# A change to a kernel

A Trainium2 kernel in raw Bass. Each change is traced through the code before it is run; then its result is given, and at the end why.

## The inputs

From the reference program:

~~~python
D_MODEL = 1024
BATCH = 1
SEQ = 256
DEPTH = 1
RET_HEADS = 8
RET_DK = 64
RET_DV = 128
RET_CHUNK = 128
ROPE_BASE = 10000.0
SB_HEADS = 8
SB_DH = 64
SB_BLOCK = 128
PEER_HEADS = 8
N_KEYS = 128
N_EXPERTS = N_KEYS * N_KEYS
PEER_TOPK = 16
PEER_DKEY = 256
PEER_CHUNK = 128
EPS = 1e-6
RET_QK = RET_HEADS * RET_DK
RET_V = RET_HEADS * RET_DV
SB_W = SB_HEADS * SB_DH
IN_SIZES = (RET_QK, RET_QK, RET_V, RET_V, SB_W, SB_W, SB_W, D_MODEL, D_MODEL)
IN_WIDTH = sum(IN_SIZES)
DEPTH_2 = 2
CHUNK = 64
N_MIXERS = 2
N_A_LAYERS = (DEPTH_2 + 1) // 2
N_B_LAYERS = DEPTH_2 // 2
SGU_CHUNK = 2 * CHUNK
SGU_HALF = D_MODEL
SGU_GROUPS = 16
SGU_GROUP_DIM = SGU_HALF // SGU_GROUPS
RWKV_HEAD_DIM = 64
RWKV_HEADS = D_MODEL // RWKV_HEAD_DIM
DECAY_LORA = 64
AAA_LORA = 64
GATE_LORA = 160
GN_EPS = 64e-5
N_SHIFT_MIX = 6
FFN_DIM = 2816
CONV_WIDTH = 3
RMS_EPS = 1e-6
_drawn_inputs = setup_inputs
def setup_inputs(seed=0):
    out = dict(first_inputs(seed))
    for name, value in second_inputs(seed + 1).items():
        if name != "x":
            out[name + "_2"] = value
    return out
def setup_inputs(seed=0):
    import zlib
    import numpy as np
    out = dict(_drawn_inputs(seed))
    spreads = {}
    factors = {'ret_k_norm': 2.995,
     'ret_group_norm': 2.78,
     'sb_q_norm': 3.978,
     'sb_k_norm': 4.257,
     'sgu_b_in_2': 3.666,
     'sgu_g_v_2': 5.213,
     'rwkv_w1_2': 8.0,
     'rwkv_w2_2': 8.0,
     'rwkv_a0_2': 3.331,
     'rwkv_a1_2': 8.0,
     'rwkv_a2_2': 8.0,
     'rwkv_k_k_2': 3.266,
     'rwkv_ln_w_2': 3.01,
     'rwkv_ln_b_2': 7.784,
     'ffn_conv_b_2': 3.216}
    for name, (base, spread) in spreads.items():
        noise = np.random.default_rng([zlib.crc32(name.encode()), seed]).standard_normal(out[name].shape)
        drawn = base * np.exp(spread * noise) if base else spread * noise
        out[name] = __import__('jax').numpy.asarray(drawn.astype(out[name].dtype))
    for name, factor in factors.items():
        out[name] = (out[name] * factor).astype(out[name].dtype)
    return out
~~~

## The kernel

This version passes the check below. Parts that the changes do not touch are left out, as marked.

~~~python
import numpy as np
import concourse.bass as bass
from concourse import mybir
P = 128
D = 1024
KT = D // P
SEQ = 256
TC = SEQ // P
HEADS = 8
DK = 64
DV = 128
N_KEYS = 128
# ... lines 13 to 16 left out
RCH = 64
NRC = SEQ // RCH
PAIRS = 8
# ... lines 20 to 30 left out
RQ, RK, RV, SQ, SK, SV, RG, GA, GB = 0, 512, 1024, 2048, 2560, 3072, 3584, 4608, 5632
# ... lines 32 to 51 left out
RAW_SLOTS = 5
# ... lines 53 to 55 left out
UNIT_AT = {}
_at = 0
for _n, _w in UNIT_PARTS:
    UNIT_AT[_n] = _at
    _at += _w
N_UNITS = _at
# ... lines 62 to 64 left out
IN_RING = {}
# ... lines 66 to 68 left out
SLOT_OF = [n % RAW_SLOTS if n < UNIT_AT["LORA1"] else (n - UNIT_AT["LORA1"]) % RAW_SLOTS for n in range(N_UNITS)]
# ... lines 70 to 72 left out
SPARSE = 64
DENSE = SEQ - SPARSE
PARTS = P // SPARSE
PICKED = SLOTS // PARTS
# ... lines 77 to 95 left out
class Steps:
    def __init__(self, eng, sem):
        self.eng, self.sem, self.n = eng, sem, 0
    def mark(self, ins):
        ins.then_inc(self.sem, 1)
        self.n += 1
    def sync(self):
        self.eng.wait_ge(self.sem, self.n)
# ... lines 104 to 106 left out
def build(nc, d_x, d_const, d_param, d_rows, d_ring, d_k12, d_u, d_v, d_up, d_down, d_brow, d_final, d_out, upto=99):
    plan = BankPlan()
    sems = {}
    def S(name):
        if name not in sems:
            sems[name] = nc.alloc_semaphore(name)
        return sems[name]
# ... lines 114 to 130 left out
    X = keep("X", [TC, D])
    XN = keep("XN", [TC, D])
    XN_AT = at - TC * D
    XT = keep("XT", [KT, SEQ])
    XT_AT = at - KT * SEQ
# ... lines 136 to 138 left out
    stat = keep("stat", [512])
    EXTRA_AT = at
# ... lines 141 to 153 left out
    def C(name):
        a, w = CONST_AT[name]
        return const[:, a:a + w]
# ... lines 157 to 284 left out
    mx_gate = view("mx_gate", XN_AT, [KT, SEQ])
# ... lines 286 to 289 left out
    rT, kT, kkT = (r_k_a[:, i, :, :] for i in range(3))
    sgT, aaT, gT = unit("sgT", 9), unit("aaT", 6), unit("gT", 7)
# ... lines 292 to 294 left out
    ssT, kfT, rateT = unit("ssT", 8), kT, bonusT
    clT = view("clT", DECAY_AT, [KT, SEQ])
    starts = view("starts", BROW_AT, [KT * SEQ])
    decT = clT
    incT = view("incT", XT_AT, [KT, SEQ])
    one_less_ka = stat[:, 360:360 + KT]
    lora = view("lora", EXTRA_AT, [4, SEQ])
# ... lines 302 to 313 left out
    m_ex, m_y, m_x2, m_y2, m_x4, m_y4 = ([by_head(f"{n}{e}", w[i]) for e, w in enumerate(lane_at)] for i, n in enumerate(("m_ex", "m_y", "m_x2", "m_y2", "m_x4", "m_y4")))
# ... lines 315 to 328 left out
    late_shifts = [by_head(f"shift{c}", w) for c, w in ((1, XT_AT + 1536), (2, SG_AT + 1536), (3, MASKS_AT))]
    assert MASKS_AT + 512 <= CONST_W
    shift = [vst[:, 0, :, :]] + [t[:, :, :] for t in late_shifts]
    dec_end = stat[:, 256:256 + 32].rearrange("p (m c) -> p m c", m=PAIRS)
# ... lines 333 to 338 stand in the diff
        return lambda r, p: t[r, p, :]
    def part_of(t, i):
        return lambda r, p: t[r, p, i, :]
    def hi_tile(h):
        late = {UNIT_AT["WO"] + 1: unit_hi[1], UNIT_AT["WO"] + 2: unit_hi[0], UNIT_AT["WO"] + 3: last_hi}
        return late.get(SPLIT_UNITS[h], unit_hi[h % HI_SLOTS])
    banks = nc.alloc_psum_tensor("bank", [P, 8 * 512], F32)
# ... lines 346 to 351 left out
    drained = [S(f"bank{b}_drained") for b in range(8)]
    raw_loaded = [S(f"raw{i}_loaded") for i in range(RAW_SLOTS)]
    release = {}
# ... lines 355 to 361 stand in the diff
        b, _, fills = plan.at[name]
        eng.wait_ge(filled[b], fills)
        return PS[b]
    def wait_drained(eng, name):
        b, k, _ = plan.at[name]
        eng.wait_ge(drained[b], k + 1)
    def drain(name, ins):
        ins.then_inc(drained[plan.at[name][0]], 1)
    def norm_ss(i, c, j):
        return stat[:, 4 * i + 2 * c + j:4 * i + 2 * c + j + 1]
    def norm_sd(i, c):
        return stat[:, 28 + 2 * i + c:29 + 2 * i + c]
    def norm_rs(i, c):
        return stat[:, 42 + 2 * i + c:43 + 2 * i + c]
    def eps_of_token(c):
        return stat[:, 488 + c:489 + c]
    def wait_rs(eng, i):
        eng.wait_ge(S("rs_ready"), 2 * i + 2)
# ... lines 380 to 387 left out
    def wait_x(eng, i, c, j):
        if i == 0:
            eng.wait_ge(S(f"x{c}_loaded"), 16)
        elif i % 2:
            wait_drained(eng, ({1: "wo", 3: "so", 5: "wo2"}[i], j, c))
        else:
            eng.wait_ge(S("experts_added" if i == 2 else "ffn_added"), {2: 0, 4: 0, 6: 4}[i] + 2 * c + j + 1)
# ... lines 395 to 401 left out
    def wait_x_hi(eng, i, b, k=None):
        n = 4 if i in split_by_token else 2
        turn = turn_order.get(i, range(4)).index(b)
        eng.wait_ge(S("x_hi_ready"), split_before[i] + n * turn + (n if k is None else k % n + 1))
    def wait_x_lo(eng, i, b):
        if i in (1, 2):
            eng.wait_ge(S("x_lo_ready"), 4 * i - 3 + b)
        else:
            wait_drained(eng, ("xt", i, b))
# ... lines 411 to 417 left out
    with nc.Block() as block:
        @block.tensor
        def _(pe):
            mm = nc.tensor.matmul
            def fill(name, fills=1):
                b, k, _ = plan.take(name, fills)
                if k:
                    pe.wait_ge(drained[b], k)
                return PS[b]
            def full(name, ins):
                ins.then_inc(filled[plan.at[name][0]], 1)
            def release_when_filled(n, name):
                b, _, fills = plan.at[name]
                release[n] = (filled[b], fills)
# ... lines 432 to 461 left out
            def rows_first(name, n, x_hi_, x_lo_, i, groups):
                outs = [fill((name, 0, c)) for c in range(TC)]
# ... lines 464 to 500 left out
            def rows(name, n, j, x_hi_, x_lo_, halves=2, arrived=None, tokens_last=False, between=None):
                outs = [fill((name, j, c)) for c in range(TC)]
# ... lines 503 to 557 left out
            def first_cols(name, n, x_hi_, x_lo_, i):
                units = [parts(n + b, KT) for b in range(2)]
                outs = [fill((name, b)) for b in range(2)]
# ... lines 561 to 825 left out
            for place in whole_tile[0:3]:
                output(N_KEYS // ROWS_RING - 1, ROWS_RING - 1, [place], last=True).then_inc(S("first_rows_summed"), 1)
# ... lines 828 to 973 left out
            def second_products(b):
                outs = [fill((name, b)) for name in ("w2", "a2")]
# ... lines 976 to 983 left out
            wait_loaded(pe, UNIT_AT["LORA2"])
# ... lines 985 to 988 left out
            release_when_filled(UNIT_AT["LORA2"], ("a2", 3))
            for b in range(4):
# ... lines 991 to 994 left out
                if b == 0:
                    pe.wait_ge(S("masks_loaded"), 16)
                    for n in range(4):
                        pe.wait_ge(S("kk_sq_ready"), n + 1)
                        o = fill(("kn", n))
# ... lines 1000 to 1014 stand in the diff
            for j in range(2):
# ... lines 1016 to 1032 stand in the diff
                    for par in range(2):
                        r = head(par)
                        start = first and (closed or i == 0)
                        ends[par] = mm(o[r, i * width:(i + 1) * width], lhs(r, p), rhs(r, p), start=start, stop=last, skip_group_check=not closed)
                return ends
            def products(name, lhs, rhs):
                full_by_heads(name, add_products(fill(name, 2), lhs, rhs))
            def wide_products(name, lhs, rhs):
                for b in range(2):
                    full_by_heads(name + (b,), add_products(fill(name + (b,), 2), lhs, rhs, range(4 * b, 4 * b + 4), 2 * DK))
            ident_of = lambda r, p: ident[r, r]
            r_and_a = lambda c: lambda r, p: r_k_a[r, 0:3:2, p, c * RCH:(c + 1) * RCH]
            a_of, r_of, b_of, k_of = (lambda c, t=t: of_chunk(t, c) for t in (kkT, rT, aaT, kfT))
# ... lines 1046 to 1100 left out
            def step_rhs(c):
# ... lines 1102 to 1104 left out
                ends = add_products(o, ak_of(c), v_of(c), closed=False, last=c == 0)
                if c:
                    made(c - 1, "ds")
                    ends = add_products(o, a_of(c), by_pair(st[c % 2]), closed=False, first=False)
# ... lines 1109 to 1112 left out
            def step_add(c):
                made(c, "kt", "bt")
                o = fill(("ds", c), 2)
                add_products(o, kt_of(c), v_of(c), closed=False, last=False)
                made(c, "u")
                full_by_heads(("ds", c), add_products(o, bt_of(c), by_pair(u8), closed=False, first=False))
            def step_out_state(c):
                add_products(fill(("y_", c), 2), r_of(c), by_pair(st[c % 2]), closed=False, last=False)
            def step_out(c, state=True):
                if c == 0:
                    fill(("y_", c), 2)
                elif state:
                    step_out_state(c)
                o = PS[plan.at[("y_", c)][0]]
                add_products(o, rk_of(c), v_of(c), closed=False, first=c == 0, last=False)
                made(c, "u")
                full_by_heads(("y_", c), add_products(o, rb_of(c), by_pair(u8), closed=False, first=False))
            pe.wait_ge(S("chunks_ready"), 1)
            plan.hold([])
# ... lines 1132 to 1137 stand in the diff
            by_token(1)
            for c in first:
                fourths(c, c)
            for c in first:
# ... lines 1142 to 1148 left out
            for c in first:
                blocks_of_32(c, c)
            k_with_both(2)
            for c in first:
# ... lines 1153 to 1158 stand in the diff
            x_of_chunk(c)
            pe.wait_ge(S("vst_loaded"), 16 * 8)
            step_rhs(0)
            by_token(2)
# ... lines 1163 to 1187 left out
            def turned(th):
# ... lines 1189 to 1191 left out
                for b in range(2):
                    o = fill(("yt", th, b), 2)
                    ends = [None, None]
# ... lines 1195 to 1235 left out
        def _(sp):
            def load(n, free=False, after=None):
                if BEFORE[n] is not None and not free:
                    wait_released(sp, BEFORE[n])
                raw, src = unit_raw[SLOT_OF[n]], d_ring[IN_RING[n]]
                if n == UNIT_AT["LORA1"]:
                    for i in range(2):
                        sp.dma_start(lora1[:, 0, :, i, :], src[:, 512 * i:512 * i + 512].rearrange("p (k n) -> p k n", k=KT)).then_inc(raw_loaded[SLOT_OF[n]], 16)
# ... lines 1244 to 1249 stand in the diff
                            wait_filled(sp, after[i])
                        w = slice(512 * i, 512 * i + 512)
                        sp.dma_start(raw[:, w], src[:, w]).then_inc(raw_loaded[SLOT_OF[n]], 16)
                else:
                    sp.dma_start(raw[:, :], src).then_inc(raw_loaded[SLOT_OF[n]], 16)
# ... lines 1255 to 1257 left out
            sp.dma_start(unit_raw[0][:, 1024:], d_ring[IN_RING[0]][:, 1024:]).then_inc(raw_loaded[0], 16)
# ... lines 1259 to 1265 left out
            last = {1: UNIT_AT["BRET"], 2: UNIT_AT["WQ"]}.get(upto, UNIT_AT["SV"])
# ... lines 1267 to 1351 left out
            if upto >= 7:
# ... lines 1353 to 1364 left out
                for c in range(NRC):
                    for par in range(2):
                        src = vtok[RCH * (c % 2):RCH * (c % 2) + RCH, c // 2, :].rearrange("p (m q v) -> p m q v", m=PAIRS, q=2)[:, :, par, :]
                        sp.dma_start(vst[RCH * par:RCH * par + RCH, c, :, :], src).then_inc(S("vst_loaded"), 16)
# ... lines 1369 to 1393 left out
        def _(act):
# ... lines 1395 to 1412 left out
            def rs_row_copied(i):
                o = wait_filled(act, ("rs_row", i))
                drain(("rs_row", i), A(rs_row, o[:, 0:SEQ], ACT.Copy))
# ... lines 1416 to 1422 left out
            def norm_split(i, gain, banks=range(4)):
                hi = xu_hi if i in (1, 3, 5) else x_hi
                for b in banks:
                    o = wait_filled(act, ("xt", i, b))
                    for k, w, part in turned_parts(i, b, o):
                        A(hi[:, k, w], part, ACT.Copy, scale=col(gain, k)).then_inc(S("x_hi_ready"), 1)
            made = [0]
            def units_ahead(last):
                while made[0] <= last:
# ... lines 1432 to 1439 left out
                    A(hi_tile(h)[:, :], unit_raw[SLOT_OF[n]][:, :], ACT.Copy).then_inc(S("unit_hi_ready"), 1)
            def copy(name, dst, scale=1.0):
                o = wait_filled(act, name)
                drain(name, A(dst, o[:, :], ACT.Copy, scale=scale))
# ... lines 1444 to 1449 left out
            A(unit_hi[0][:, 1024:], unit_raw[0][:, 1024:], ACT.Copy).then_inc(S("unit_hi_ready"), 1)
# ... lines 1451 to 1457 left out
            def gated(j):
                for c in range(TC):
                    o = wait_filled(act, ("proj", j, c))
                    drain(("proj", j, c), A(proj[:, c, j * 512:(j + 1) * 512], o[:, :], ACT.Silu if j < 9 else ACT.Sigmoid, scale=norm_rs(0, c)))
            def rows_squared(p):
                for n in range(2):
# ... lines 1464 to 1466 left out
                    for c in range(TC):
                        at_ = 400 + 2 * h + c
                        A(ret_junk[:, 2 * n + c, :], o[:, c * DV:(c + 1) * DV], ACT.Square, accum_out=stat[:, at_:at_ + 1]).then_inc(S("ret_squared"), 1)
                act.wait_ge(S("ret_squared"), 4 * p + 4)
                w = slice(416 + 4 * p, 420 + 4 * p)
                A(stat[:, w], stat[:, 400 + 4 * p:404 + 4 * p], ACT.Sqrt, scale=1.0 / DV, bias=eps).then_inc(S("ret_sd"), 1)
            def retention_hi(b):
                hi_of(("rt", b), ret_hi[:, 2 * b:2 * b + 2, :], ("ret_group_norm", 2 * b))
            for j in range(N_WIN):
# ... lines 1476 to 1504 left out
                if upto >= 2 and j in (0, 1, 4, 5):
                    act.wait_ge(S("qk_ms"), s + 1)
                    for c in range(TC):
                        a, z = 16 * s + HEADS * c, 16 * s + HEADS * (c + 1)
                        A(stat[:, 128 + a:128 + z], stat[:, 64 + a:64 + z], ACT.Sqrt, scale=1.0 / DK, bias=eps_of_token(c)).then_inc(S("qk_sd"), 1)
# ... lines 1510 to 1546 left out
            def rows_hi_of(i, q):
                act.wait_ge(S(f"u{q}_loaded"), i * 16 + 16)
                A(rows_hi[q % 2][:, :], rows_raw[q][:, :], ACT.Copy).then_inc(S("u_hi_ready"), 1)
# ... lines 1550 to 1558 left out
            def hidden_lo_part(t, q):
                act.wait_ge(S("hidden_filled"), t + 1)
                A(hidden_lo[:, :], PS[q % 4][:, 0:SEQ], ACT.Copy).then_inc(S("hidden_lo_ready"), 1)
# ... lines 1562 to 1582 left out
            def half_round(i, first=False):
                for q in range(ROWS_RING):
# ... lines 1585 to 1590 left out
                    A(rows_hi[q % 2][:, :], rows_raw[q][:, :], ACT.Copy).then_inc(S("u_hi_ready"), 1)
# ... lines 1592 to 1600 left out
            def activations_hi(t, p):
                A(a_hi[p % 2][:, :, :], table[:, bass.ds(t, 2), 0:DENSE], ACT.Copy).then_inc(S("a_hi_ready"), 1)
                A(a_lo[p % 2][:, :, DENSE:], table[:, bass.ds(t, 2), P:DENSE], ACT.Copy).then_inc(S("a_hi_ready"), 1)
            def output_round(i, first=False, last=False):
                for q in range(ROWS_RING):
# ... lines 1606 to 1611 left out
                    A(rows_hi[q % 2][:, :], rows_raw[q][:, :], ACT.Copy).then_inc(S("v_hi_ready"), 1)
# ... lines 1613 to 1654 left out
            for c in range(TC):
                A(sq_junk[:, c, :], vv[:, c, :], ACT.Square, accum_out=stat[:, 432 + c:433 + c]).then_inc(S("vv_ss"), 1)
            act.wait_ge(S("ms_ready"), 1)
            A(stat[:, 434:436], stat[:, 434:436], ACT.Sqrt).then_inc(S("sd_ready"), 1)
            units_ahead(UNIT_AT["SU"] + 3)
            def u_gelu(b):
# ... lines 1661 to 1663 left out
                drain(("su", b), t)
# ... lines 1665 to 1667 left out
            for b in range(4):
# ... lines 1669 to 1673 left out
                A(y_hi[:, 2 * b:2 * b + 2, :], PS[plan.at[("sp", b)][0]][:, :], ACT.Copy).then_inc(S("y_hi_ready"), 1)
# ... lines 1675 to 1678 left out
            def feed_forward(l):
# ... lines 1680 to 1682 left out
                def hi_up(n, s, turn, half=None):
                    for v in range(2) if half is None else (half,):
                        act.wait_ge(S(f"up{s}{v}_loaded"), turn + (before[s] + 16))
                        A(whole(up_hi[s][v]), whole(up_raw[l][s][v]), ACT.Copy).then_inc(S(f"up_hi{v}_ready"), 1)
                def hi_down(n, s, turn):
                    act.wait_ge(S(f"down{s}_loaded"), turn + (before[s] + 16))
                    A(whole(down_hi[s]), whole(down_raw[s]), ACT.Copy).then_inc(S("down_hi_ready"), 1)
                def block_(n, s, first):
                    if not first:
                        act.wait_ge(S("h_raw_ready"), n + (base_ - 1))
                    for j in range(4):
                        act.wait_ge(S("up_filled"), n * 4 + (4 * base_ + j + 1))
                        A(acc[:, s, j, :], PS[j][:, 0:SEQ], ACT.Copy).then_inc(S("tap2_ready"), 1)
# ... lines 1696 to 1701 left out
                    A(whole(h_hi[s]), whole(h_raw[s]), ACT.Copy).then_inc(S("h_hi_ready"), 1)
# ... lines 1703 to 1733 left out
            for b in range(4):
                o = wait_filled(act, ("xt", 4, b))
                A(XT[:, 2 * b:2 * b + 2, :], o[:, :].rearrange("p (m t) -> p m t", m=2), ACT.Copy).then_inc(S("xt_copied"), 1)
            def mix_hi_of(name):
                _, x, _ = mixes[MIX.index(name)]
                for k in range(KT):
                    act.wait_ge(S("mix_ready"), KT * MIX.index(name) + k + 1)
                    A(splits[name][0][:, k, :], x[:, k, :], ACT.Copy, scale=col("norm_mix1", k)).then_inc(S("mx_hi_ready"), 1)
# ... lines 1742 to 1745 left out
            drain(("lora1",), A(lora[64:128, 0, :], o[64:128, 0:SEQ], ACT.Copy))
            units_ahead(UNIT_AT["K"] + 2)
            for b in range(4):
# ... lines 1749 to 1753 left out
                for name, dst, bias in (("w2", sgT, "w0"), ("a2", aaT, "a0")):
# ... lines 1755 to 1757 left out
                    drain((name, b), t)
# ... lines 1759 to 1777 left out
            g1 = unit_raw[SLOT_OF[UNIT_AT["GATE1"]]]
            for k in range(KT):
                w = g1[:, k * 160:(k + 1) * 160]
                t = A(w, w, ACT.Copy, scale=col("norm_mix1", k))
# ... lines 1782 to 1791 left out
            units_ahead(UNIT_AT["V"])
            copy(("r", 2), rT[:, 4:6, :])
            units_ahead(UNIT_AT["V"] + 1)
            copy(("r", 3), rT[:, 6:8, :])
# ... lines 1796 to 1803 stand in the diff
            A(sgT[:, :, :], sgT[:, :, :], ACT.Exp, scale=DECAY_SCALE).then_inc(S("exp_ready"), 1)
            A(decT[:, :, :], clT[:, :, :], ACT.Exp, scale=DECAY_SCALE).then_inc(S("exp_ready"), 1)
            units_ahead(UNIT_AT["V"] + 3)
            for j in range(2):
                for c in range(TC):
                    copy(("v", j, c), vtok[:, c, j * 512:(j + 1) * 512])
            act.wait_ge(S("bonus_ready"), 1)
# ... lines 1811 to 1818 stand in the diff
                    copy((name, c), dst(c))
            lane = lambda c: c % 3
            of = lambda t: lambda c: t[lane(c)][:, :, :]
            kept = lambda t: lambda c: t[c][:, :, :]
            def out_rows(c):
                copy(("y_", c), ys[:, c, :, :])
            def eighths(cs):
                copies(cs, "y8", lambda c: rb_x[c][:, :, 1, :])
            def by_token(c):
                copies([c], "bt", kept(btok))
                copies([c], "kt", kept(ktok))
            def bonus_sums(th):
# ... lines 1831 to 1834 left out
                drain(("bo", th), t)
            by_token(0)
            copies(first, "x2", of(m_x2))
            by_token(1)
            copies(first, "x4", of(m_x4))
            eighths(first)
            copies(first, "mT", of(m_y2))
            copies(first, "nT", of(m_x4))
            for th in range(TC):
                bonus_sums(th)
            last = range(NRC - 1, NRC)
            by_token(2)
            copies(last, "x2", of(m_x2))
            copies(last, "x4", of(m_x4))
            eighths(last)
# ... lines 1850 to 1863 stand in the diff
            units_ahead(UNIT_AT["WO"] + 3)
            def yg_hi_of(th):
                for b in range(2):
                    act.wait_ge(S("yg_ready"), 2 * th + b + 1)
                    o = PS[plan.at[("yt", th, b)][0]]
                    A(yg_hi[:, 4 * b:4 * b + 4, th * P:(th + 1) * P], o[:, :].rearrange("p (j t) -> p j t", j=4), ACT.Copy).then_inc(S("yg_hi_ready"), 1)
            yg_hi_of(0)
            rows_deviation(2)
# ... lines 1872 to 1874 left out
            rows_deviation(NRC - 1)
# ... lines 1876 to 1881 left out
        def _(ve):
# ... lines 1883 to 1932 left out
            def lo_of(name, dst, hi, gain=None):
                o = wait_filled(ve, name)
                ve.wait_ge(S("turned_hi"), hi_made[name])
                for m in range(2):
                    src = o[:, m * SEQ:(m + 1) * SEQ]
# ... lines 1938 to 1942 left out
                drain(name, t)
            def norm_split(i, gain, x_lo_, banks=None):
                hi = xu_hi if i in (1, 3, 5) else x_hi
                for b in banks or turn_order.get(i, range(4)):
# ... lines 1947 to 1952 left out
                    else:
                        drain(("xt", i, b), t)
            def copy(name, dst):
                o = wait_filled(ve, name)
                drain(name, V.tensor_copy(dst, o[:, :]))
            def add_rows(name):
                def add(c, j):
                    o = wait_filled(ve, (name, j, c))
                    x = X[:, c, j * 512:(j + 1) * 512]
                    drain((name, j, c), V.tensor_tensor(x, o[:, :], x, ALU.add))
# ... lines 1963 to 1973 left out
            def head_norm(s):
# ... lines 1975 to 1987 left out
                if s >= 2:
                    for c in range(TC):
                        drain(("proj", j, c), V.tensor_tensor(y[c], x[c], gain, ALU.mult))
# ... lines 1991 to 2010 left out
                for c in range(TC):
                    drain(("proj", j, c), V.tensor_tensor(y[c][:, :, second], part(c, 1), x[c][:, :, second], ALU.add))
# ... lines 2013 to 2018 left out
            def decayed(h):
# ... lines 2020 to 2023 left out
                drain(("rs", h), V.tensor_tensor(PT[:, h % 2, SEQ:384], o[:, SEQ:384], decay[:, h, 0:P], ALU.mult))
            def stick_logits(half):
                if half:
                    ve.wait_ge(S("stick_w_ready"), half)
                for h in range(4):
# ... lines 2029 to 2032 left out
                    drain(("zs", 4 * half + h), V.tensor_scalar(Z[:, h, P:2 * P], o[:, P:2 * P], DK ** -0.5, None, ALU.mult))
# ... lines 2034 to 2040 left out
            def stick_weights(half):
                for h in range(4):
                    o = wait_filled(ve, ("cum", 4 * half + h))
                    drain(("cum", 4 * half + h), V.tensor_tensor(Z[:, h, :], Z[:, h, :], o[:, 0:384], ALU.subtract))
                wait_drained(ve, ("cum", 4 * half + 3))
                V.tensor_copy(stat[:, 480:481], C("ones")[:, 0:1]).then_inc(S("stick_log_ready"), 1)
# ... lines 2047 to 2058 left out
            def scaled_and_gated(p):
                ve.wait_ge(S("ret_sd"), p + 1)
                step(V.reciprocal(stat[:, 448 + 4 * p:452 + 4 * p], stat[:, 416 + 4 * p:420 + 4 * p]))
                for h in (2 * p, 2 * p + 1):
# ... lines 2063 to 2068 left out
                    drain(("ry", h), t)
# ... lines 2070 to 2101 left out
            for j in range(2):
                for c in range(TC):
                    wait_drained(ve, ("proj", 9 + j, c))
                    o = wait_filled(ve, ("ya", j, c))
                    drain(("ya", j, c), V.tensor_tensor(half_rows(c, j), o[:, :], gates(GA, c, j), ALU.mult))
            for j in range(2):
                for c in range(TC):
# ... lines 2109 to 2112 left out
                    drain(("yb", j, c), V.tensor_tensor(half_rows(c, j), o[:, :], half_rows(c, j), ALU.add))
# ... lines 2114 to 2126 left out
            for b in range(4):
# ... lines 2128 to 2133 left out
                drain(("xt", 1, b), t)
# ... lines 2135 to 2195 left out
            for c in range(TC):
# ... lines 2197 to 2200 left out
                V.tensor_tensor(g4, g4, bc(stat[:, 464:472].unsqueeze(2), [HEADS, TOPK]), ALU.mult).then_inc(S("pick_ready"), 1)
            ve.wait_ge(S("pick_ready"), TC)
            for part in range(PARTS):
                of, slots = slice(part * SPARSE, (part + 1) * SPARSE), slice(part * PICKED, (part + 1) * PICKED)
# ... lines 2205 to 2209 left out
            for part in range(PARTS):
                of, slots = slice(part * SPARSE, (part + 1) * SPARSE), slice(part * PICKED, (part + 1) * PICKED)
                step.mark(V.tensor_copy(picked_gate[of, :], pick[P - SPARSE:P, 2, 1, slots]))
            V.tensor_scalar(picked_place[:, :], picked_h, float(SPARSE), picked_lane, ALU.mult, ALU.add).then_inc(S("pick_ready"), 1)
            for c in range(TC):
# ... lines 2215 to 2217 left out
                drain(("pk", c), V.tensor_copy(pickT[2][:, c * P:(c + 1) * P], o[:, 2 * P:3 * P]))
# ... lines 2219 to 2222 left out
            step(V.tensor_copy(ones_bank[:, :], bc(C("ones")[:, 0:1], [512])))
            def one_hots(n):
                V.tensor_tensor(onehot1[:, :, :], bc(iota_bank[:, 0:N_KEYS].unsqueeze(1), [4, N_KEYS]),
                                bc(pickT[0][:, bass.ds(n * 4, 4)].unsqueeze(2), [4, N_KEYS]), ALU.is_equal)
                of = lambda j, q: pickT[j][:, bass.ds(n * 4 + q, 1)]
# ... lines 2228 to 2295 left out
            def add_rows_of_experts(c, h):
                last = c == TC - 1 and h == 1
                ve.wait_ge(*((S("rows_used"), N_KEYS) if last else (S("first_rows_summed"), 2 * c + h + 1)))
# ... lines 2299 to 2305 left out
            def add_open_banks(sem, turn, ready, count):
                def add(c, h):
                    last = c == TC - 1 and h == 1
                    ve.wait_ge(*((S(ready), count) if last else (S("first_rows_summed"), 3 * turn + 2 * c + h + 1)))
# ... lines 2310 to 2325 left out
            def rows_biased(j):
                for c in range(TC):
                    o = wait_filled(ve, ("sv", j, c))
                    drain(("sv", j, c), V.scalar_tensor_tensor(vv[:, c, j * 512:(j + 1) * 512], o[:, :], norm_rs(2, c), b_v[:, j * 512:(j + 1) * 512], ALU.mult, ALU.add))
            rows_biased(0)
            for b in range(4):
# ... lines 2332 to 2334 left out
                drain(("xt", 2, b), t)
# ... lines 2336 to 2338 left out
            V.tensor_tensor(ws[:, :, :], unit_raw[SLOT_OF[UNIT_AT["WS"]]][:, :].rearrange("p (g t) -> p g t", g=16), bc(C("up_to").unsqueeze(1), [16, P]), ALU.mult).then_inc(S("ws_ready"), 1)
            ve.wait_ge(S("vv_ss"), 2)
            V.tensor_scalar(stat[:, 434:436], stat[:, 432:434], 1.0 / D, EPS, ALU.mult, ALU.add).then_inc(S("ms_ready"), 1)
            ve.wait_ge(S("sd_ready"), 1)
            step(V.reciprocal(stat[:, 436:438], stat[:, 434:436]))
            for c in range(TC):
                V.tensor_scalar(vv[:, c, :], vv[:, c, :], stat[:, 436 + c:437 + c], None, ALU.mult).then_inc(S("vv_ready"), 1)
            def y_lo_of(b):
                ve.wait_ge(S("y_hi_ready"), b + 1)
                drain(("sp", b), V.tensor_tensor(y_lo[:, 2 * b:2 * b + 2, :], PS[plan.at[("sp", b)][0]][:, :],
# ... lines 2349 to 2439 left out
            mixed("V")
            for b in range(4):
                ve.wait_ge(S("mix_ready"), KT * len(mixes))
# ... lines 2443 to 2449 stand in the diff
            ve.wait_ge(S("cl_ready"), 1)
            V.tensor_tensor(sgT[:, :, :], clT[:, :, :], sgT[:, :, :], ALU.subtract).then_inc(S("cl_before_ready"), 1)
            by_bank = lambda b: wait_filled(ve, ("kn", b))[:, :].rearrange("p (m t) -> p m t", m=2)
# ... lines 2453 to 2456 left out
            V.tensor_tensor(kfT[:, :, :], kT[:, :, :], rateT[:, :, :], ALU.mult).then_inc(S("kf_ready"), 1)
# ... lines 2458 to 2461 left out
            for b in range(4):
                step.mark(V.tensor_tensor(by_bank(b), two(kkT, b), by_bank(b), ALU.mult))
            step.sync()
            ve.wait_ge(S("exp_ready"), 3)
            for b in range(4):
                step.mark(V.scalar_tensor_tensor(two(kkT, b), by_bank(b), -1.0, two(sgT, b), ALU.mult, ALU.mult))
            step.sync()
            for b in range(4):
                step.mark(V.tensor_tensor(by_bank(b), two(aaT, b), by_bank(b), ALU.mult))
# ... lines 2471 to 2485 stand in the diff
                o = wait_filled(ve, (name, c))
                drain((name, c), V.tensor_copy(dst[:, :, :], eight(o)))
            def step_state(c):
# ... lines 2489 to 2491 left out
                drain(("ds", c), V.tensor_tensor(st[(c + 1) % 2][:, :, :], o, bc(dec_end[:, :, c:c + 1], [PAIRS, DK]), ALU.mult))
            each = lambda a, c: stat[:, a + PAIRS * c:a + PAIRS * (c + 1)]
# ... lines 2494 to 2496 left out
                V.tensor_scalar(each(64, c), each(64, c), 1.0 / DK, None, ALU.mult).then_inc(S("rows_mean_ready"), 1)
# ... lines 2498 to 2501 left out
            def rows_squares(c):
                rows_variance(c, (S("rows_squared"), c + 1))
            def rows_scaled(c):
                ve.wait_ge(S("sd_ready"), c + 3)
                step(V.reciprocal(each(96, c), each(128, c)))
                ve.wait_ge(S("rows_shift_ready"), (3, 1, 2, 4)[c])
                if c < NRC - 1:
                    ve.wait_ge(S("rows_weighted"), c + 1)
                y = ys[:, c, :, :]
                if c == NRC - 1:
                    o = eight(PS[plan.at[("y_", c)][0]])
                    step(V.tensor_tensor(o, o, bc(each(96, c).unsqueeze(2), [PAIRS, DK]), ALU.mult))
                    drain(("y_", c), V.tensor_tensor(y, o, shift[c], ALU.add))
                else:
                    step(V.tensor_tensor(y, y, bc(each(96, c).unsqueeze(2), [PAIRS, DK]), ALU.mult))
                    V.tensor_tensor(y, y, shift[c], ALU.add).then_inc(S("ys_ready"), 1)
            def masked_pairs(c, name, dst, masks, across=None):
                for b in range(2):
# ... lines 2520 to 2526 left out
                    drain((name, c, b), t)
# ... lines 2528 to 2532 left out
            def power_turned(c, name, src, dst):
                wait_drained(ve, (name, c))
                V.transpose(dst[lane(c)][:, :, :], src[lane(c)][:, :, :]).then_inc(S("turned"), 1)
# ... lines 2536 to 2544 left out
            def summed(c, name, after=None):
# ... lines 2546 to 2549 left out
                drain((name, c), V.tensor_tensor(r, eight(o), r, ALU.add))
# ... lines 2551 to 2582 left out
            summed(c, "r3", "r2")
            summed(c, "r4", "r3")
            blocks_turned(c)
            step_copy(1, "rhs", rhs8)
# ... lines 2587 to 2600 stand in the diff
            rows_squares(1)
            step_copy(c, "rhs", rhs8)
            rows_scaled(1)
            step_copy(c, "u", u8)
            rows_mean(2)
            def yg_of(th):
                for b in range(2):
                    o = wait_filled(ve, ("yt", th, b))[:, :].rearrange("p (j t) -> p j t", j=4)
                    V.tensor_tensor(o, o, gT[:, 4 * b:4 * b + 4, th * P:(th + 1) * P], ALU.mult).then_inc(S("yg_ready"), 1)
            def yg_lo_of(th):
                for b in range(2):
                    ve.wait_ge(S("yg_hi_ready"), 2 * th + b + 1)
# ... lines 2613 to 2620 stand in the diff
            ve.wait_ge(S("rows_mean_ready"), c + 1)
            V.scalar_tensor_tensor(o, bc(each(64, c).unsqueeze(2), [PAIRS, DK]), -1.0 / DK, o, ALU.mult, ALU.add).then_inc(S("rows_mean_ready"), 1)
            yg_lo_of(0)
            rows_squares(2)
            rows_variance(c, (S("last_squared"), 1))
            step.mark(V.tensor_tensor(o, o, ln_w[:, :, :], ALU.mult))
            rows_scaled(2)
            step.sync()
            rows_scaled(c)
# ... lines 2630 to 2637 left out
        def _(g):
# ... lines 2639 to 2750 left out
            for j, mu in enumerate((1, 4)):
                step.mark(TT(lora_mix[:, :, j], col("mu", 8 * mu, KT), gain, ALU.mult))
            step.sync()
            wait_loaded(g, UNIT_AT["LORA1"])
# ... lines 2755 to 2761 stand in the diff
            g.wait_ge(S("compact_ready"), len(compact))
            for par in range(2):
                half = DK // 2
                step(nc.gpsimd.memset(eu16_c[DK * par:DK * par + half, half:DK], 0.0))
            step(nc.gpsimd.memset(starts[:, :], 1.0))
            nc.gpsimd.memset(starts[:, :].rearrange("p (n t) -> p n t", t=RCH)[:, :, 0:1], 0.0).then_inc(S("zeroed"), 1)
            norm_done(4)
            units_lo(UNIT_AT["WO"])
# ... lines 2770 to 2772 left out
            nc.gpsimd.tensor_tensor(bonusT[:, :, :], rT[:, :, :], kfT[:, :, :], ALU.mult).then_inc(S("bonus_ready"), 1)
# ... lines 2774 to 2816 left out
def _constants():
# ... lines 2818 to 2835 left out
    same = r // RCH == q // RCH
# ... lines 2837 to 2910 left out
~~~

## The check

Each version is built for the chip and then run in the instruction-level simulator with its race detector on. The run must end, and the outputs must be finite and agree with the reference within bounds. A version can fail by a data race, a semaphore race, a deadlock, NaN or inf, wrong values, a read of memory that it has not written, or a refusal by the build. The simulator fills memory that was never written with NaN and refuses most reads of bytes that still belong to an earlier tile.

## Change 1, to the kernel above

~~~diff
--- before.py
+++ after.py
@@ -333,6 +333,8 @@
     bonus = stat[:, 320:320 + 32].rearrange("p (c m) -> p c m", c=NRC)
     def head(par):
         return slice(DK * par, DK * par + DK)
+    def last_ranks(c):
+        return slice(DK * c, DK * c + 32)
     def of_chunk(t, c):
         return lambda r, p: t[r, p, c * RCH:(c + 1) * RCH]
     def by_pair(t):
@@ -355,7 +357,7 @@
     hi_made = {}
     def wait_loaded(eng, n):
         same = [m for m in range(n + 1) if SLOT_OF[m] == SLOT_OF[n]]
-        eng.wait_ge(raw_loaded[SLOT_OF[n]], 16 * sum(2 if m in (UNIT_AT["LORA1"], UNIT_AT["LORA2"]) else 4 if m >= UNIT_AT["WO"] else 1 for m in same))
+        eng.wait_ge(raw_loaded[SLOT_OF[n]], 16 * sum(2 if m in (UNIT_AT["LORA1"], UNIT_AT["LORA2"]) else 3 if m == UNIT_AT["GATE2"] else 4 if m >= UNIT_AT["WO"] else 1 for m in same))
     def wait_released(eng, n):
         eng.wait_ge(*release[n])
     def wait_filled(eng, name):
@@ -1000,15 +1002,20 @@
                         full(("kn", n), mm(o[:, :], C("head_ones"), ssT[:, 2 * n:2 * n + 2, :], start=True, stop=True))
                     plan.hold([("kn", n) for n in range(4)])
                     plan.next = plan.at[("xt", 4, 0)][0]
+            def full_by_heads(name, last):
+                for t in last:
+                    full(name, t)
             g1 = unit_raw[SLOT_OF[UNIT_AT["GATE1"]]]
             pe.wait_ge(S("gate1_scaled"), 1)
             pe.wait_ge(S("mix_ready"), KT * (MIX.index("G") + 1))
-            o = fill(("lg",))
+            o = fill(("lg",), 2)
             for k in range(KT):
                 mm(o[:, 0:SEQ], g1[:, k * 160:k * 160 + 128], mx_gate[:, k, :], start=k == 0, stop=k == KT - 1)
+            ends = [None, None]
             for k in range(KT):
-                t = mm(o[0:32, SEQ:2 * SEQ], g1[:, k * 160 + 128:(k + 1) * 160], mx_gate[:, k, :], start=k == 0, stop=k == KT - 1)
-            full(("lg",), t)
+                for c in range(TC):
+                    ends[c] = mm(o[last_ranks(c), SEQ:SEQ + P], g1[:, k * 160 + 128:(k + 1) * 160], mx_gate[:, k, c * P:(c + 1) * P], start=k == 0, stop=k == KT - 1)
+            full_by_heads(("lg",), ends)
             release_when_filled(UNIT_AT["GATE1"], ("lg",))
             hi_arrived("V")(KT - 1)
             lo_arrived("V")(KT - 1)
@@ -1016,17 +1023,20 @@
                 rows("v", UNIT_AT["V"] + 2 * j, j, *splits["V"])
             g2 = whole_unit(UNIT_AT["GATE2"])
             wait_drained(pe, ("lg",))
-            for b in range(4):
-                o = fill(("g2", b))
-                for m in range(2):
-                    at_ = (2 * b + m) * P
-                    mm(o[:, m * SEQ:(m + 1) * SEQ], g2[:, at_:at_ + P], lora[:, 2, :], start=True, stop=False)
-                    t = mm(o[:, m * SEQ:(m + 1) * SEQ], g2[:, 1024 + at_:1024 + at_ + P], lora[:, 3, :], start=False, stop=True)
-                full(("g2", b), t)
-            release_when_filled(UNIT_AT["GATE2"], ("g2", 3))
-            def full_by_heads(name, last):
-                for t in last:
-                    full(name, t)
+            for b in range(2):
+                outs = [fill(("g2", c, b)) for c in range(TC)]
+                for m in range(4):
+                    at_ = (4 * b + m) * P
+                    for c in range(TC):
+                        mm(outs[c][:, m * P:(m + 1) * P], g2[:, at_:at_ + P], lora[:, 2, c * P:(c + 1) * P], start=m == 0, stop=False, skip_group_check=True)
+                for m in range(4):
+                    at_ = 1024 + (4 * b + m) * P
+                    for c in range(TC):
+                        r = last_ranks(c)
+                        t = mm(outs[c][:, m * P:(m + 1) * P], g2[r, at_:at_ + P], lora[r, 3, 0:P], start=False, stop=m == 3, skip_group_check=True)
+                        if m == 3:
+                            full(("g2", c, b), t)
+            release_when_filled(UNIT_AT["GATE2"], ("g2", 1, 1))
             def add_products(o, lhs, rhs, ps=range(PAIRS), width=DK, first=True, last=True, closed=True):
                 ends = [None, None]
                 for i, p in enumerate(ps):
@@ -1132,6 +1142,7 @@
             first = range(3)
             for c in first:
                 x_of_chunk(c)
+            pe.wait_ge(S("chunks_ready"), 2)
             by_token(0)
             for c in first:
                 squares(c, c)
@@ -1153,6 +1164,7 @@
                 within_64(c, c)
             for c in first:
                 inverse(c, c)
+            pe.wait_ge(S("bonus_scaled"), 1)
             for th in range(TC):
                 bonus_sums(th)
             c = NRC - 1
@@ -1244,6 +1256,10 @@
                 elif n == UNIT_AT["LORA2"]:
                     for i in range(2):
                         sp.dma_start(raw[DK * i:DK * i + DK, 0:D], src[0:DK, D * i:D * i + D]).then_inc(raw_loaded[SLOT_OF[n]], 16)
+                elif n == UNIT_AT["GATE2"]:
+                    sp.dma_start(raw[:, 0:D], src[:, 0:D]).then_inc(raw_loaded[SLOT_OF[n]], 16)
+                    for c in range(TC):
+                        sp.dma_start(raw[last_ranks(c), D:], src[0:32, D:]).then_inc(raw_loaded[SLOT_OF[n]], 16)
                 elif n >= UNIT_AT["WO"]:
                     for i in range(4):
                         if after:
@@ -1796,8 +1812,9 @@
             units_ahead(UNIT_AT["V"] + 2)
             o = wait_filled(act, ("lg",))
             A(lora[:, 2, :], o[:, 0:SEQ], ACT.Sigmoid)
-            act.wait_ge(S("zeroed"), 1)
-            drain(("lg",), A(lora[0:32, 3, :], o[0:32, SEQ:2 * SEQ], ACT.Sigmoid))
+            for c in range(TC):
+                t = A(lora[last_ranks(c), 3, 0:P], o[last_ranks(c), SEQ:SEQ + P], ACT.Sigmoid)
+            drain(("lg",), t)
             act.wait_ge(S("cl_ready"), 1)
             A(incT[:, :, :], clT[:, :, :], ACT.Exp, scale=-DECAY_SCALE).then_inc(S("exp_ready"), 1)
             act.wait_ge(S("cl_before_ready"), 1)
@@ -1811,8 +1828,10 @@
             for m in range(KT):
                 t = A(bonusT[:, m, :], bonusT[:, m, :], ACT.Copy, scale=col("r_k", m))
             t.then_inc(S("bonus_scaled"), 1)
-            for b in range(4):
-                copy(("g2", b), gT[:, 2 * b:2 * b + 2, :])
+            for b in range(2):
+                for c in range(TC):
+                    o = wait_filled(act, ("g2", c, b))
+                    drain(("g2", c, b), A(gT[:, 4 * b:4 * b + 4, c * P:(c + 1) * P], o[:, :].rearrange("p (m t) -> p m t", m=4), ACT.Copy))
             first = range(3)
             def copies(cs, name, dst):
                 for c in cs:
@@ -1850,14 +1869,14 @@
             out_rows(0)
             units_ahead(UNIT_AT["WO"])
             copies(last, "mT", of(m_y2))
+            copies(last, "nT", of(m_x4))
             def rows_deviation(c):
                 act.wait_ge(S("ms_ready"), c + 2)
                 at_ = 128 + PAIRS * c
                 A(stat[:, at_:at_ + PAIRS], stat[:, at_:at_ + PAIRS], ACT.Sqrt).then_inc(S("sd_ready"), 1)
-            rows_deviation(0)
-            copies(last, "nT", of(m_x4))
             wait_filled(act, ("ds", 1))
             units_ahead(UNIT_AT["WO"] + 1)
+            rows_deviation(0)
             out_rows(1)
             out_rows(2)
             rows_deviation(1)
@@ -2443,7 +2462,7 @@
                 drain(("xt", 4, b), V.tensor_copy(stat[:, 482 + b:483 + b], C("ones")[:, 0:1]))
             for b in range(4):
                 wait_drained(ve, ("w2", b))
-            ve.wait_ge(S("zeroed"), 2)
+            ve.wait_ge(S("zeroed"), 1)
             flat = lambda t: t[:, :, :].rearrange("p m t -> p (m t)")
             V.tensor_tensor_scan(flat(clT), starts[:, :], flat(sgT), 0.0, ALU.mult, ALU.add).then_inc(S("cl_ready"), 1)
             mix_lo_of("V")
@@ -2471,15 +2490,12 @@
             step.sync()
             for b in range(4):
                 drain(("kn", b), V.tensor_tensor(two(aaT, b), by_bank(b), two(incT, b), ALU.mult))
-            step.mark(V.tensor_copy(dec_end, decT[:, :, :].rearrange("p m (c t) -> p m c t", t=RCH)[:, :, :, RCH - 1]))
             for b in range(4):
                 wait_drained(ve, ("kn", b))
             ve.wait_ge(S("bonus_ready"), 1)
-            step.mark(V.tensor_tensor(rT[:, :, :], rT[:, :, :], decT[:, :, :], ALU.mult))
-            step.mark(V.tensor_tensor(kfT[:, :, :], kfT[:, :, :], incT[:, :, :], ALU.mult))
-            step.sync()
-            ve.wait_ge(S("bonus_scaled"), 1)
-            V.tensor_copy(stat[:, 481:482], C("ones")[:, 0:1]).then_inc(S("chunks_ready"), 1)
+            V.tensor_tensor(rT[:, :, :], rT[:, :, :], decT[:, :, :], ALU.mult).then_inc(S("chunks_ready"), 1)
+            V.tensor_tensor(kfT[:, :, :], kfT[:, :, :], incT[:, :, :], ALU.mult).then_inc(S("chunks_ready"), 1)
+            step(V.tensor_copy(dec_end, decT[:, :, :].rearrange("p m (c t) -> p m c t", t=RCH)[:, :, :, RCH - 1]))
             eight = lambda o: o[:, :].rearrange("p (m v) -> p m v", m=PAIRS)
             lane = lambda c: c % 3
             def step_copy(c, name, dst):
@@ -2587,14 +2603,14 @@
             rows_mean(0)
             k_with_both(c)
             step_copy(1, "u", u8)
-            rows_squares(0)
             ve.wait_ge(S("ln_loaded"), 32)
             step_state(1)
             summed(c, "w", "r4")
             blocks_turned(c, "w")
-            rows_scaled(0)
+            rows_squares(0)
             step_copy(2, "rhs", rhs8)
             summed(c, "tt", "w")
+            rows_scaled(0)
             step_copy(2, "u", u8)
             rows_mean(1)
             step_state(2)
@@ -2613,8 +2629,9 @@
                     w = (slice(None), slice(4 * b, 4 * b + 4), slice(th * P, (th + 1) * P))
                     o = PS[plan.at[("yt", th, b)][0]][:, :].rearrange("p (j t) -> p j t", j=4)
                     drain(("yt", th, b), V.tensor_tensor(yg_lo[w], o, yg_hi[w].bitcast(F32), ALU.subtract))
-            for b in range(4):
-                wait_drained(ve, ("g2", b))
+            for b in range(2):
+                for c in range(TC):
+                    wait_drained(ve, ("g2", c, b))
             o = eight(wait_filled(ve, ("y_", c)))
             V.tensor_reduce(each(64, c), o, AX, ALU.add).then_inc(S("rows_mean_ready"), 1)
             yg_of(0)
@@ -2755,7 +2772,6 @@
             TT(lora1[:, 1, :, :, :], lora1[:, 0, :, :, :], bc(lora_mix.unsqueeze(3), [KT, 2, DK]), ALU.mult).then_inc(S("lora1_scaled"), 1)
             g.wait_ge(S("lora1_scaled"), 1)
             TT(lora1[:, 0, :, :, :], lora1[:, 0, :, :, :], bc(gain.unsqueeze(2).unsqueeze(3), [KT, 2, DK]), ALU.mult).then_inc(S("lora1_scaled"), 1)
-            nc.gpsimd.memset(lora[:, 3, :], 0.0).then_inc(S("zeroed"), 1)
             g.wait_ge(S("masks_loaded"), 16)
             for dst, name in compact:
                 nc.gpsimd.tensor_tensor(dst, C(name)[:, 0:DK], C(name)[:, DK:P], ALU.add).then_inc(S("compact_ready"), 1)
~~~

### Trace

**Step 1. Hunks in order.**
- `last_ranks(c)`: partitions 0:32 and 64:96.
- `wait_loaded`: GATE2 counts 3 DMAs.
- PE `lg`: two fills; the 32-rank tail is split by token half into quadrants 0 and 2, columns 256:384.
- PE `g2`: tiles become (token half, b), with K=32 tails at rows 0 and 64.
- PE: `chunks_ready` 2 before `by_token(0)`; `bonus_scaled` before `bonus_sums`.
- SP: GATE2 loads in three pieces.
- ACT: two tail sigmoids, no `zeroed` wait; `g2` copies reshaped; `rows_deviation(0)` later.
- VE: `zeroed` 1; two `chunks_ready` increments; `dec_end` last; `rows_squares(0)` and `rows_scaled(0)` later; `g2` drain waits renamed.
- GpSimd: lora memset removed.

**Step 2. GATE2 load count.** `raw[:, 0:D]` adds 16, and `raw[last_ranks(c), D:]` adds 16 for c=0 and again for c=1: 48 in all. `wait_loaded` now multiplies 16 by 3 for that unit. A wait therefore needs all three. The source is `src[0:32, D:]` both times, 1024 columns, matching the destination. The raw rows 32:64 and 96:128 of the second half stay old. Does anything read them? The tail matmul uses `g2[r, at_:at_ + P]` with r = 0:32 or 64:96, `at_` from 1024 to 1920, so it does not.

**Step 3. `lg` accumulation.** The first group covers columns 0:256 on all quadrants and closes at k=7. The next matmul, c=0 k=0 with `start`, clears bits of quadrant 0 over the whole bank. The PSUM page of the Trainium skill says that only bits are cleared, so the finished columns 0:256 keep their data. c=1 k=0 starts quadrant 2. Does the interleaving of the open pair damage either? c=0 touches partitions 0:32, c=1 touches 64:96: different quadrants, and groups in different quadrants are independent. At k=1..7 each adds onto its own bits. Output starts 0 and 64 are legal column tiles. Different column tiles may share a bank on disjoint partitions.

**Step 4. `lg` semaphores.** `fill(("lg",), 2)` promises two fills; `full_by_heads(("lg",), ends)` increments on `ends[0]` and `ends[1]`, the k=7 matmuls. `full_by_heads` is now defined above this use. ACT's `wait_filled` asks for the recorded total, and `release_when_filled` records the same. One `drain` is attached, to the c=1 sigmoid; the c=0 sigmoid and the `lora[:, 2, :]` write precede it on ACT's FIFO. The count of drains per take stays one.

**Step 5. lora row 3 without the memset.** ACT writes `lora[0:32, 3, 0:128]` and `lora[64:96, 3, 0:128]` from PSUM partitions of the same numbers. PE waits `wait_drained(pe, ("lg",))` and reads `lora[r, 3, 0:P]` for those two slices. Unwritten bytes such as partitions 32:64 or columns 128:256 are never operands, so no NaN enters. With the memset gone, nothing remains for the `zeroed` wait on ACT to order in this row. The remaining increment is the one on `starts`' reset columns, and VE's `zeroed` 1 is met only by it; the full memset before it is a `step`.

**Step 6. `g2` by hand.** b=0: outs are two banks. m=0 c=0: `start`, columns 0:128, clears that bank; m=0 c=1 clears the other. m=1, 2, 3 lack start: bits are clear in their columns, so they overwrite. Second pass, m=0 c=0: K=32 row tile 0 adds onto bank outs[0]; c=1: row tile 64 adds onto outs[1]. Can two row tiles write one bank together? Row tile 0 goes only to outs[0] and row tile 64 only to outs[1], so that pair never shares a bank. The full-height pass uses all row groups, including each tail's own, so a tail follows it through the same rows. `full` fires at m=3 for each c. b=1 repeats with offsets 512..896 and 1536..1920, and the last full is ("g2",1,1), which releases the unit.
Math: ranks 0:128 from row 2 with token slice c, ranks 128:160 from row 3 with half c. Complete.

**Step 7. `g2` readers and banks.** ACT copies (0,0), (1,0), (0,1), (1,1), in fill order, into `gT[:, 4b:4b+4, cP:(c+1)P]`: [128,4,128] from 512 columns. VE waits the same four names. Four takes as before. Does filling two before computing block? The second fill needs an earlier drain, not (0,0)'s; ACT's `v` copies come earlier in its stream and its `bonus_ready` wait depends on GpSimd, not on `g2`.

**Step 8. `chunks_ready`.** Increment 1 is the `rT` product, increment 2 the `kfT` product, on VE in order. Before increment 1, VE has waited all `kn` drains, which are the `aaT` writes, and `kkT` was covered by `step.sync()`. So after value 1, r, a and b operands are ready, k is not. The body of `x_of_chunk` is left out; its operands cannot be confirmed, though `k_with_both` is the separately named product with k. After value 2 `by_token(0)` may read k. Each level has one producer, so no alternative increment can meet the wait.

**Step 9. `bonus_scaled` moved.** ACT scales `bonusT` and increments before the `g2` copies. PE now waits on it directly before `bonus_sums`, which keeps that read ordered. VE's later tile writes follow `x` fills, which PE issues after `g2`; ACT's `exp` passes were already waited for through `exp_ready`. The `bonus_ready` wait still guards the in-place `rT` and `kfT` writes.

**Step 10. `dec_end` after the signal.** The copy reads `decT` at DECAY_AT after PE may proceed. VE writes to reused bytes follow it, and `step` waits for it before `step_state`. The exposed writer would be ACT's `bt` and `kt` copies into `btok` and `ktok`, if those sat over DECAY_AT. Their placement is left out. No printed line shows an overlap.

**Step 11. Late order.** ACT: nT copy, `ds` 1, WO+1, then `rows_deviation(0)` awaiting `ms_ready` 2. VE: `step_copy(1, "u")`, `step_state(1)`, `w`, `blocks_turned`, `rows_squares(0)`. `ds` 1 needs u of chunk 1, earlier on VE; nT no longer sits behind the deviation. Then `rows_scaled(0)` awaits `sd_ready` 3, supplied by ACT after `rows_squares(0)`, and `out_rows(1)` precedes `rows_mean(1)`. `out_rows(2)` needs `step_copy(2, "u")`, which VE reaches after `rows_scaled(0)`. No cycle among printed lines; whether PE's `w` fill takes the bank of `y_1` depends on lines left out.

**Step 12. Weighing.** No printed line gives a fault. The riskiest access is the tail read `lora[r, 3, 0:P]` after the memset's removal, closed by the two ACT writes and `wait_drained(pe, ("lg",))`. Residual risk lies in the hidden placement of `btok` and the hidden waits on `chunks_ready`. The forecast is a pass.

Verdict before the run: it passes the check (chance of passing: 77 in 100).

### Result

The version failed with a data race.

~~~text
PsumBankConflict: PSUM bank conflict (core 0): DVE READ(bank) and the earlier PE WRITE(bank) both use PSUM bank 1, partitions 0-31, and nothing orders them: the earlier instruction is PE instruction #8883 and engine DVE is only synchronized with PE instructions through #8846.
Prior Instruction I-7328 :  PE Matmult out=[dt.float32@bank_set+640:[[4096, 64], [1, 64]]] in=[dt.float32@const_49_set:[[3712, 64], [1, 64]], dt.float32@const_49_set+448:[[3712, 64], [1, 64]]] start_tensor_calc=True stop_tensor_calc=True tile_size=(64, 64) tile_position=(0, 0) 
Current Instruction I-14279 : DVE TensorReduce wait:S[bank1_filled]>=40 out=[dt.float32@stat_56_set+72:[[512, 128], [1, 8]]] in=[dt.float32@bank_set+512:[[4096, 128], [64, 8], [1, 64]]] op=AluOpType.add axis=AxisListType.X  update:S[rows_mean_ready]++1
~~~

## Trying a fix

The message's DVE reduce writes `stat` from column 72, eight columns: `each(64, 1)`. It reads bank 1 and increments `rows_mean_ready` itself, as the printed tail reduce after the `g2` waits does; that tail is meant for the last chunk, where `each(64, 3)` starts at 88. The change's `for c in range(TC):` around `wait_drained(ve, ("g2", c, b))` sits directly in VE's function and leaves `c` at 1. So `wait_filled(ve, ("y_", c))` asks for chunk 1's old fill, bank 1 at count 40, which does not order PE's later write #8883; DVE knows PE only through #8846. The tail's later uses of `c` go wrong likewise. A repair must keep the tail on chunk 3; renaming the loop's variable cures every use. Other added `c` loops show no such printed use.

~~~diff
--- before.py
+++ after.py
@@ -2631,6 +2631,6 @@
                     drain(("yt", th, b), V.tensor_tensor(yg_lo[w], o, yg_hi[w].bitcast(F32), ALU.subtract))
             for b in range(2):
-                for c in range(TC):
-                    wait_drained(ve, ("g2", c, b))
+                for th in range(TC):
+                    wait_drained(ve, ("g2", th, b))
             o = eight(wait_filled(ve, ("y_", c)))
             V.tensor_reduce(each(64, c), o, AX, ALU.add).then_inc(S("rows_mean_ready"), 1)
~~~

With `c` still 3, the reduce waits for `("y_", 3)`, writes from column 88, and its wait of `c + 1` asks for 4 as before the change. All four `g2` drains are still awaited, and no semaphore count changes. `th` is otherwise a parameter in the printed VE functions. The risk is a second fault in the last steps that the stop hid, such as the reshaped gate data; a pass is likely. Chance of passing: 87 in 100.

The patched version passed the check.

The pass confirms that the rebound `c` was the fault; it proves no single hunk alone, and the patched version was not run on a chip. The line that binds Vector's `c` before the tail is left out, so the value 3 is inferred from the printed calls; the pass agrees with it. The patch cures the fault: the tail works on the last chunk again. It adds no wait and gives up no overlap and no part of the change. Another place would be the tail itself, with `NRC - 1` in place of every `c`, at more lines.

## Why change 1 failed

The deciding rule comes from the code's Python: a `for` target in the Vector function body outlives its loop. Before the change the loop over the `g2` drains used only `b`, which left the tail's `c` alone.

A chip would be harmed (not run): the reduce reads the bank of the wrong chunk on any timing, and `("y_", 3)` loses its drain because `rows_scaled(1)` takes the other branch. The Trainium skill's PSUM page adds that such an overlap raises `PSUM_COLLISION` and corrupts reads.

The trace in hindsight. Step 7 went wrong. It recorded "VE waits the same four names" which is true, but it did not ask what the new loop leaves in `c`. Step 1 had already called these waits only "renamed", although the hunk also adds a loop that binds `c`. The lines printed after it use `c`, up to `rows_variance(c, (S("last_squared"), 1))` and `rows_scaled(c)`.

That `c` had to be the last chunk could be read off: Vector calls `rows_scaled(0)`, `rows_scaled(1)`, `rows_scaled(2)` and then `rows_scaled(c)`, and `rows_scaled` has a branch for `c == NRC - 1` that drains `("y_", c)`.

Step 11 walked Vector's late order but stopped short of these lines. Step 12's "No printed line gives a fault" is false: it placed the residual risk in hidden placements and hidden waits, while the fault stood in a printed hunk. The patched version passed with those hidden parts untouched.

To carry over. When a change adds or renames a loop variable in a function body, check whether later statements of that body, or functions defined in it, read the name before it is bound again. Evaluate them with the value that the name then holds, which after an added loop is the loop's last value.
